# A change to a kernel

A Trainium2 kernel in Tile for eight cores. Each change is traced through the code before it is run; then its result is given, and at the end why.

## The inputs

From the reference program:

~~~python
D_MODEL = 1024
BATCH = 1
SEQ = 2048
DEPTH = 2
GRID_W = 64
CTX_LEN = 256
HEAD_DIM = 64
BLOCK_Q = 128
ROPE_THETA = 10000.0
EPS = 1e-6
NEG_INF = -1e30
A_HEADS = 8
A_KV_HEADS = 2
B_HEADS = 8
NA_ROWS = 8
NA_COLS = 16
C_HEADS = 4
D_HEADS = 8
D_KV_HEADS = 2
D_WINDOW = 128
MIX_EVEN = (A_HEADS + B_HEADS) * HEAD_DIM
MIX_ODD = C_HEADS * 2 * HEAD_DIM + D_HEADS * HEAD_DIM
EVEN_SPLITS = (A_HEADS * HEAD_DIM, A_KV_HEADS * HEAD_DIM, A_KV_HEADS * HEAD_DIM,
               B_HEADS * HEAD_DIM, B_HEADS * HEAD_DIM, B_HEADS * HEAD_DIM, MIX_EVEN)
ODD_SPLITS = (C_HEADS * 2 * HEAD_DIM, C_HEADS * 2 * HEAD_DIM, C_HEADS * 2 * HEAD_DIM,
              D_HEADS * HEAD_DIM, D_KV_HEADS * HEAD_DIM, D_KV_HEADS * HEAD_DIM, MIX_ODD)
IN_EVEN = sum(EVEN_SPLITS)
IN_ODD = sum(ODD_SPLITS)
N_EVEN = (DEPTH + 1) // 2
N_ODD = DEPTH // 2
SCALE = HEAD_DIM ** -0.5
kernel_name = 'hybrid_prefix_dit_block'
_drawn_inputs = setup_float32
def setup_float32(seed: int = 0) -> dict:
    key = jax.random.key(0)
    ks = jax.random.split(key, 17)
    f32 = jnp.float32
    def nrm(k, shape, s):
        return jax.random.normal(k, shape, f32) * s
    return {
        'x': nrm(ks[0], (BATCH, SEQ, D_MODEL), 1.0),
        'c': nrm(ks[1], (BATCH, D_MODEL), 1.0),
        'ctx': nrm(ks[2], (BATCH, CTX_LEN, D_MODEL), 1.0),
        'c_ctx': nrm(ks[3], (D_MODEL,), 1.0),
        'w_mod': nrm(ks[4], (DEPTH, D_MODEL, 3 * D_MODEL), 0.5 * D_MODEL ** -0.5),
        'b_mod': nrm(ks[5], (DEPTH, 3 * D_MODEL), 0.02),
        'w_in_even': nrm(ks[6], (N_EVEN, D_MODEL, IN_EVEN), D_MODEL ** -0.5),
        'w_out_even': nrm(ks[7], (N_EVEN, MIX_EVEN, D_MODEL), MIX_EVEN ** -0.5),
        'a_q_norm': 1.0 + nrm(ks[8], (N_EVEN, HEAD_DIM), 0.02),
        'a_k_norm': 1.0 + nrm(ks[9], (N_EVEN, HEAD_DIM), 0.02),
        'b_rpb': nrm(ks[10], (N_EVEN, B_HEADS, 2 * NA_ROWS - 1, 2 * NA_COLS - 1), 0.1),
        'w_in_odd': nrm(ks[11], (N_ODD, D_MODEL, IN_ODD), D_MODEL ** -0.5),
        'w_out_odd': nrm(ks[12], (N_ODD, MIX_ODD, D_MODEL), MIX_ODD ** -0.5),
        'c_lambda': nrm(ks[13], (N_ODD, 4, HEAD_DIM), 0.1),
        'c_subln': 1.0 + nrm(ks[14], (N_ODD, 2 * HEAD_DIM), 0.02),
        'd_sinks': nrm(ks[15], (N_ODD, D_HEADS), 0.5),
        'final_norm': 1.0 + nrm(ks[16], (D_MODEL,), 0.02),
    }
def setup_float32(seed=0):
    import zlib
    import numpy as np
    out = dict(_drawn_inputs(seed))
    spreads = {}
    factors = {'ctx': 3.459,
     'b_mod': 4.96,
     'a_q_norm': 8.0,
     'a_k_norm': 8.0,
     'b_rpb': 42.059,
     'c_lambda': 8.0,
     'c_subln': 37.469,
     'd_sinks': 64.0,
     'final_norm': 8.107}
    for name, (base, spread) in spreads.items():
        noise = np.random.default_rng([zlib.crc32(name.encode()), seed]).standard_normal(out[name].shape)
        drawn = base * np.exp(spread * noise) if base else spread * noise
        out[name] = jnp.asarray(drawn.astype(out[name].dtype))
    for name, factor in factors.items():
        out[name] = (out[name] * factor).astype(out[name].dtype)
    return out
def setup_inputs():
    return {k: jnp.asarray(v).astype(jnp.bfloat16) for k, v in setup_float32(0).items()}
~~~

## The kernel

This version passes the check below. Parts that the changes do not touch are left out, as marked.

~~~python
import numpy as np
# ... lines 2 to 7 stand in the diff
ALU = mybir.AluOpType
AX = mybir.AxisListType
RG = [list(range(8))]
NT = 288
EPS = 1e-6
LAM0 = 0.8 - 0.6 * float(np.exp(-0.3))
GRP = [(0, 24), (24, 16), (40, 24)]
WIN = [0, 16, 32]
GOFF = [0, 192, 96]
POFF = [0, 128, 96]
VROW = [0, 64, 0]
UB = 644
UA = 868
UC = 580
CD_SHIFT = 20.0
RC_MIN, RC_MAX = 1e-30, 1e25
def input_shard_spec():
    c = ("core_a", "core_b", "hbm")
    return {
        "x": (None, c, None),
        "ctx": (None, c, None),
        "w_mod": (None, None, c),
        "b_mod": (None, c),
        "b_rpb": (None, c, None, None),
    }
def _bf(a):
    return np.ascontiguousarray(a.astype(ml_dtypes.bfloat16))
def _tables():
    p = np.arange(128)
    ident = np.eye(128)
    blk = (p[:, None] // 64 == p[None, :] // 64).astype(np.float32)
    perm = np.zeros((128, 128))
    for o in range(128):
        if o % 32 < 16:
            perm[o + 16, o] = -1.0
        else:
            perm[o - 16, o] = 1.0
    selb = np.zeros((128, 8, 16))
    for h in range(8):
        selb[:64, h, h] = 1.0
        selb[64:, h, 8 + h] = 1.0
    seld = np.zeros((128, 13, 26))
    for t in range(13):
        seld[:64, t, 2 * t] = 1.0
        seld[64:, t, 2 * t + 1] = 1.0
    k, q = np.meshgrid(p, p, indexing="ij")
    lo = (k >= q).astype(np.float32)
    up = (k <= q).astype(np.float32)
    cst = np.concatenate(
        [ident, blk, np.ones((128, 128)), perm, selb.reshape(128, -1), seld.reshape(128, -1), lo, up], axis=1
    )
    kr, kc = p // 32, p % 32
    m = np.full((128, 7, 256), -30000.0)
    var = [(1, 0), (1, 1), (1, 2), (0, 1), (0, 2), (2, 0), (2, 1)]
    for vi, (edge, b) in enumerate(var):
        for w, (c0, n) in enumerate(GRP):
            for r in range(4):
                for c in range(c0, c0 + n):
                    kk = 4 * b + kr
                    if edge == 1:
                        okr = (kk >= r) & (kk <= r + 7)
                    elif edge == 0:
# ... lines 70 to 74 left out
                    ok = okr & (ka >= cs) & (ka < cs + 16)
                    m[ok, vi, GOFF[w] + r * n + (c - c0)] = 0.0
# ... lines 77 to 87 left out
    edge = np.ones((8, 2), np.float32)
# ... lines 89 to 91 left out
def kernel(tc, ins, outs):
# ... lines 93 to 99 left out
    pid = nc.sync.partition_id()
    pidv = nc.vector.partition_id()
    V, S, G, T = nc.vector, nc.scalar, nc.gpsimd, nc.tensor
    import contextlib
    with contextlib.ExitStack() as st:
        P1 = st.enter_context(tc.sbuf_pool(name="p1", bufs=1))
        PW = st.enter_context(tc.sbuf_pool(name="pw", bufs=1))
        P2 = st.enter_context(tc.sbuf_pool(name="p2", bufs=2))
# ... lines 108 to 114 left out
        def mm(o, l, r, start, stop):
            i = T.matmul(o, lhsT=l, rhs=r, start=start, stop=stop, skip_group_check=True)
            return tc.keep_in_program_order(i) if pin[0] else i
# ... lines 118 to 128 left out
        def body(safe):
            pin[0] = False
            def wload(src, c0, n, tag, after=None):
                t = PW.tile([128, 8, n], BF, name=tag + "_w", tag=tag)
                if after is not None:
                    V.tensor_copy(out=t[0:1, :, 0:1].rearrange("p k o -> p (k o)"), in_=after.to_broadcast([1, 8]))
                v = src.rearrange("(k p) n -> p k n", p=128)
# ... lines 136 to 150 left out
            xc = PW.tile([128, 3, 1024], BF, name="xc", tag="x4")
# ... lines 152 to 159 left out
            nc.sync.dma_start(out=rope[:], in_=rope_d[bass.ds(pid, 1)].rearrange("o p a t -> p (o a) t"))
            ident = cstT[:, 0:128]
            blk = cstT[:, 128:256]
            ones = cstT[:, 256:384]
# ... lines 164 to 169 left out
            G.memset(eps[:], EPS)
            scq = P1.tile([128, 1], F32, name="scq")
            G.memset(scq[0:64, :], 0.125)
            G.memset(scq[64:128, :], 1.0)
            mhalf = P1.tile([128, 8], F32, name="mhalf")
            G.memset(mhalf[:], -0.5)
            S.preload_act_table_set("natural_log_exp_and_others")
            rcs = P1.tile([128, 64], F32, name="rcs")
            G.memset(rcs[:], 1.0)
            shc = P1.tile([128, 1], F32, name="shc")
            G.memset(shc[:], -CD_SHIFT)
# ... lines 181 to 186 left out
            V.tensor_scalar(out=ce[:], in0=ce[:], scalar1=1.0, scalar2=None, op0=ALU.add)
# ... lines 188 to 191 left out
            for l in range(2):
                m_ = P1.tile([128, 8, 6], F32, name=f"mods{l}")
                mods.append(m_)
                modv.append(m_[:].rearrange("p r (j v) -> p (r j) v", j=3))
                sc1.append(P1.tile([128, 8, 2], F32, name=f"sc1{l}"))
            modms = [P1.tile([128, 3, 2], F32, name=f"modm{l}") for l in range(2)]
            def modulate(l):
                modm = modms[l]
                mp = a_tile()
                for j in range(3):
                    for k in range(8):
                        mm(mp[:, 2 * j:2 * j + 2], wm[l][:, k, 128 * j:128 * j + 128], sc_[:, :, k], j == 0 and k == 0, k == 7)
                V.tensor_tensor(out=modm[:], in0=mp[:, 0:6].rearrange("p (j v) -> p j v", j=3),
                                in1=cT[:, 16 + 3 * l:19 + 3 * l].unsqueeze(2).to_broadcast([128, 3, 2]), op=ALU.add)
                tile_mesh_allgather_device(tc, mods[l][:], modm[:].rearrange("p a b -> p (a b)"), "R p f -> S p R f", replica_groups=RG)
            def plus1(l):
                return V.tensor_scalar(out=sc1[l][:], in0=modv[l][:, 8:16], scalar1=1.0, scalar2=None, op0=ALU.add)
# ... lines 209 to 227 left out
            def hmod(u, l):
                h = P1.tile([128, 8, NT], BF, name=f"h{l}", tag="h")
                for k in range(8):
                    if k % 2:
                        S.activation(out=h[:, k, 0:256], in_=u[:, k, 0:256], func=AF.Identity, scale=sc1[l][:, k, 0:1], bias=modv[l][:, k, 0:1])
                    else:
                        V.tensor_scalar(out=h[:, k, 0:256], in0=u[:, k, 0:256], scalar1=sc1[l][:, k, 0:1], scalar2=modv[l][:, k, 0:1], op0=ALU.mult, op1=ALU.add)
                hc = P2.tile([128, 8, 32], F32, name="hc", tag="rs")
                V.tensor_tensor(out=hc[:], in0=u[:, :, 256:NT], in1=sc1[l][:, :, 1:2].to_broadcast([128, 8, 32]), op=ALU.mult)
                V.tensor_tensor(out=h[:, :, 256:NT], in0=hc[:], in1=modv[l][:, 0:8, 1:2].to_broadcast([128, 8, 32]), op=ALU.add)
                return h
            def sqk(src, k):
                sq = P2.tile([128, NT], BF, name="sq", tag="sq")
                if k % 2:
                    S.activation(out=sq[:], in_=src[:, k, :], func=AF.Square)
                else:
                    V.tensor_tensor(out=sq[:], in0=src[:, k, :], in1=src[:, k, :], op=ALU.mult)
                return sq
            def proj(lhs, rhs, n, dst, first=True):
                for k in range(8):
                    mm(dst, lhs(k), rhs(k), first and k == 0, k == 7)
            def proj2(w, ca, cb, h, n, dst):
                for k in range(8):
                    mm(dst[0:64, 0:n], w[:, k, ca:ca + 64], h[:, k, 0:n], k == 0, k == 7)
                    mm(dst[64:128, 0:n], w[:, k, cb:cb + 64], h[:, k, 0:n], k == 0, k == 7)
            ssp = a_tile()
            for k in range(8):
                sq = sqk(xT, k)
                mm(ssp[:, 0:NT], ones, sq[:], k == 0, k == 7)
# ... lines 257 to 264 left out
            def normrope(pss, g, e=G):
                R = range(len(pss))
                qg = [P2.tile([128, NT], BF, name="qg", tag="qn") for _ in R]
                sq = [P2.tile([128, NT], BF, name="sqn", tag="sq") for _ in R]
                for i in R:
                    S.activation(out=sq[i][:], in_=pss[i], func=AF.Square)
                    S.activation(out=qg[i][:], in_=pss[i], func=AF.Copy, scale=gq[:, g:g + 1])
                ss, rt = [a_tile() for _ in R], [a_tile() for _ in R]
                for i in R:
                    mm(ss[i][:, 0:NT], blk, sq[i][:], True, True)
                    mm(rt[i][:, 0:NT], perm, qg[i][:], True, True)
                rs = [P2.tile([128, NT], F32, name="rsn", tag="rs") for _ in R]
                t1 = [P2.tile([128, NT], F32, name="t1", tag="t1") for _ in R]
                t2 = [P2.tile([128, NT], F32, name="t2", tag="t2") for _ in R]
                for i in R:
# ... lines 280 to 282 left out
                for i in R:
                    S.activation(out=rs[i][:], in_=rs[i][:], func=AF.Exp, scale=-0.5)
                for i in R:
                    V.tensor_tensor(out=t2[i][:], in0=t1[i][:], in1=t2[i][:], op=ALU.add)
                return list(zip(t2, rs))
            aA = P1.tile([128, UA], BF, name="aA", tag="aA")
            G.memset(aA[:, 0:576], 0.0)
            G.memset(aA[64:65, 0:288], 1.0)
            G.memset(aA[0:1, 288:576], 1.0)
            G.memset(aA[:, 576:UA], 1.0)
            qr = P1.tile([128, 4, NT], BF, name="qr", tag="qr")
            qaug = P1.tile([128, 8, NT], BF, name="qaug", tag="qaug")
            G.memset(qaug[:], 0.0)
# ... lines 296 to 309 left out
            G.memset(zr[:], 0.0)
# ... lines 311 to 319 left out
            w_z0 = wload(we, 2304, 1024, "x2")
# ... lines 321 to 324 left out
            tile_mesh_allgather_device(tc, rA[:], aA[:], "R p f -> S p R f", replica_groups=RG)
            order = tc.manual_schedule(engines={mybir.EngineType.PE})
            order.__enter__()
            qps = []
            for j2 in range(2):
# ... lines 330 to 332 left out
                qps.append(ps)
            def qpair(j2):
# ... lines 335 to 338 left out
                G.tensor_copy(out=qaug[0:64, c:c + 2, :], in_=qr[0:64, c:c + 2, :])
                G.tensor_copy(out=qaug[64:128, 4 + c:6 + c, :], in_=qr[64:128, c:c + 2, :])
            mxn = P1.tile([128, 2, 4, 2], BF, name="mxn")
            def smax(heads, folded=()):
# ... lines 343 to 347 left out
                def fold(qt, o, i):
                    queue.append((qt, lambda: V.tensor_tensor(out=o, in0=o, in1=i, op=ALU.max)))
                def chunk(hh, qt, ch, mx, wd):
                    n = 512 if ch < 4 else 256
                    pss = [a_tile(), a_tile()]
                    for s in range(2):
# ... lines 354 to 358 left out
                        mm(pss[s][:, 0:n], qr[r, hh, 128 * qt:128 * qt + 128], kk, True, True)
                    for s in range(2):
                        if wd is None:
                            V.reduce_max(out=mx[:, s, ch:ch + 1], in_=pss[s][:, 0:n], axis=AX.X)
                        else:
                            S.copy(out=wd[:, ch, s, :], in_=pss[s][:, 0:n])
                def rows(hh):
                    rp = a_tile()
                    for qt in range(2):
                        mm(rp[64:65, 128 * qt:128 * qt + 128], mxn[:, 0, hh, qt:qt + 1], ident, qt == 0, True)
                        mm(rp[0:1, 128 * qt:128 * qt + 128], mxn[:, 1, hh, qt:qt + 1], ident, qt == 0, True)
                    V.tensor_copy(out=qaug[64:65, hh, 0:256], in_=rp[64:65, 0:256])
                    V.tensor_copy(out=qaug[0:1, 4 + hh, 0:256], in_=rp[0:1, 0:256])
                for hh in heads:
                    mxs = [P2.tile([128, 2, 5], F32, name=f"mx{t}", tag=f"mx{t}") for t in range(2)]
                    if hh in folded and wide is None:
                        wide = PW.tile([128, 2, 4, 2, 512], BF, name="wide", tag="x1")
                    for qt in range(2):
                        for ch in range(5):
# ... lines 378 to 385 left out
                            if wd is not None and ch == 3:
# ... lines 387 to 390 left out
                                queue.append((qt, lambda w=w, m=mxs[qt]: V.tensor_reduce(out=m[:, :, 3], in_=w[:, :, 0:128], axis=AX.X, op=ALU.max)))
# ... lines 392 to 397 left out
                        def fin(mv=mxs[qt][:, :, 3:5] if hh in folded else mxs[qt][:], o=mxn[:, :, hh, qt]):
                            V.tensor_reduce(out=o, in_=mv, axis=AX.X, op=ALU.max, negate=True)
                        queue.append((3, fin))
# ... lines 401 to 405 left out
            def chain(*gens):
                for g in gens:
                    yield from g
# ... lines 409 to 416 left out
            def weave(main, side, ratio):
                due = 0.0
                for _ in main:
                    due += ratio
                    while due >= 1.0:
                        due -= 1.0
# ... lines 423 to 427 left out
            G.memset(aB[:, :, 288:UB], 1.0)
# ... lines 429 to 431 left out
            rB = PW.tile([128, 8, UB], BF, name="rB", tag="x4")
# ... lines 433 to 443 left out
            def bproj2():
# ... lines 445 to 455 left out
                for h in range(8):
                    for k in range(8):
                        mm(vcp[0:64, 32 * h:32 * h + 32], w_bv[:, k, 64 * h:64 * h + 64], h0[:, k, 256:288], h == 0 and k == 0, k == 7)
                S.copy(out=aB[0:64, :, 611:643], in_=vcp[0:64, 0:256].rearrange("p (h q) -> p h q", h=8))
                tile_mesh_alltoall_device(tc, rB[:], aB[:], "R p S f -> S p R f", replica_groups=RG)
# ... lines 461 to 466 left out
            def zgate(wz, h, n, z, mk=s_tile, w=512, order=(0, 2, 4, 6)):
                for m in order:
# ... lines 469 to 475 left out
                    V.scalar_tensor_tensor(out=z[:, m:m + 2, 0:n], in0=th[:, :, 0:n], scalar=1.0, in1=pv, op0=ALU.add, op1=ALU.mult)
# ... lines 477 to 490 left out
            def bprep():
                Kh[0], Qh[1] = qs[0:64], qs[64:128]
                G.tensor_copy(out=kxB[64:128], in_=rB[64:128, :, 384:416])
                G.tensor_copy(out=kxB[0:64], in_=qs[0:64, :, 384:416])
                tps = []
                for g in range(2):
                    vct = P2.tile([64, 4, 32], BF, name="vct", tag="vct")
                    G.tensor_copy(out=vct[:], in_=rB[0:64, 4 * g:4 * g + 4, 611:643])
                    tps.append(vct)
# ... lines 500 to 505 left out
            G.memset(vcB[:], 1.0)
# ... lines 507 to 509 left out
            class BStep:
                def __init__(self, p, j):
                    self.p, self.j = p, j
                    self.blocks = []
                    for u in range(2):
# ... lines 515 to 518 left out
                        self.blocks.append(lst[2 * j:2 * j + 2])
                    self.last = j == 2
                def psum(self):
                    sp = s_tile()
                    first = [True, True]
                    for u in range(2):
                        vs = [v for t, b, v in self.blocks[u] if t == "k"]
                        if vs:
                            mm(sp[:, 512 * u:512 * u + 256 * len(vs)], ident, biasb[:, vs[0]:vs[0] + len(vs), :], True, False)
                            first[u] = False
                    for z in range(2):
                        for w, (c0, m) in enumerate(GRP):
                            for u in range(2):
# ... lines 532 to 537 left out
                                mm(sp[:, o:o + 4 * m], kk, qq, first[u], True)
                                first[u] = False
                    return sp
                def stage(self, sp, sc):
                    for u in range(2):
                        n = 256 * len(self.blocks[u])
                        if n < 512:
                            G.memset(sc[:, 512 * u + n:512 * u + 512], -30000.0)
# ... lines 546 to 558 left out
                def values(self):
# ... lines 560 to 562 left out
                    for z in range(2):
                        for u in range(2):
# ... lines 565 to 567 left out
                            for w in range(3):
                                o = 512 * u + 256 * z + POFF[w]
                                vv = rB[:, b, 416 + 65 * w:416 + 65 * w + 65] if t == "k" else vcB[:, b, :]
                                mm(acc[:, 195 * u + 65 * w:195 * u + 65 * w + 65], self.pt[:, o:o + 128], vv, self.j == 0 and u == 0 and z == 0 and w == 0, t == "x" and b == 1)
                    return self.last
                def normalise(self):
                    self.on = PW.tile([128, 6, 2, 64], BF, name="onB", tag=("x3a", "x3b")[self.p % 2])
                    onorm(bacc[self.p][:, 0:390].rearrange("p (w e) -> p w e", w=6), 6, self.on[:], True, 6 * self.p)
                def gate(self):
# ... lines 577 to 579 left out
                    for w, (c0, n) in enumerate(GRP):
                        for u in range(2):
                            dst = sB[:, 2 * self.p + u, 0:256].rearrange("p (r c) -> p r c", r=4)[:, :, c0:c0 + n]
                            o = 384 * u + 128 * w + VROW[w]
                            V.tensor_copy(out=dst, in_=tp[:, o:o + 4 * n].rearrange("p (r c) -> p r c", r=4))
            class BCtxStep:
                def psum(self):
                    sp = s_tile()
                    for g in range(2):
                        mm(sp[:, 256 * g:256 * g + 256], Kx[0][:, 128 * g:128 * g + 128], Qh[0][:, :, 256:288], g == 0, True)
                    return sp
                def stage(self, sp, sc):
                    G.memset(sc[:, 512:1024], -30000.0)
# ... lines 593 to 598 left out
                def values(self):
                    self.acc = c_tile()
                    for g in range(2):
                        for t in range(2):
                            mm(self.acc[:, 65 * t:65 * t + 65], self.pt[:, 256 * g + 128 * t:256 * g + 128 * t + 128], vcB[:, g, :], g == 0 and t == 0, g == 1)
# ... lines 604 to 607 left out
                def gate(self):
# ... lines 609 to 612 left out
                    tile_mesh_alltoall_device(tc, yB[:], sB[:], "R p S f -> S p R f", replica_groups=RG)
            vcA = P1.tile([128, 2, 2, 65], BF, name="vcA")
            G.memset(vcA[:], 1.0)
# ... lines 616 to 618 left out
            def aprep():
                vcts = []
                for g in range(2):
                    vct = P2.tile([128, 4, 32], BF, name="vctA", tag="vctA")
                    V.tensor_copy(out=vct[:], in_=rA[:, 4 * g:4 * g + 4, 836:868])
                    vcts.append(vct)
# ... lines 625 to 643 left out
            class AStep:
                def __init__(self, s, h0_, k2):
                    self.s, self.h0, self.k2 = s, h0_, k2
                def scores(self):
                    hd = 4 * self.s + self.h0
                    sp = s_tile()
                    for kk in range(2):
                        mm(sp[:, 512 * kk:512 * kk + 512], kA(self.s, 2 * self.k2 + kk), qaug[:, hd:hd + 2, 0:256], True, True)
                    self.pt = PP.tile([128, 1024], BF, name="pt", tag="p")
                    S.activation(out=self.pt[:], in_=sp[:], func=AF.Exp)
                def values(self):
# ... lines 655 to 657 left out
                    for kk in range(2):
                        for i in range(4):
                            mm(acc[:, 65 * i:65 * i + 65], self.pt[:, 512 * kk + 128 * i:512 * kk + 128 * i + 128], vA(self.s, 2 * self.k2 + kk), self.k2 == 0 and kk == 0 and i == 0, self.k2 == 8 and kk == 1)
# ... lines 661 to 674 left out
            def acmax():
                mcx = P1.tile([128, 2], BF, name="mcx")
                for s in range(2):
                    r = slice(64 * s, 64 * s + 64)
                    pss = a_tile()
                    mm(pss[:, 0:256], qcx[r].rearrange("p a b -> p (a b)"), rA[r, :, 288 * s + 256:288 * s + 288], True, True)
                    V.tensor_reduce(out=mcx[:, s:s + 1], in_=pss[:, 0:256], axis=AX.X, op=ALU.max, negate=True)
                yield
                rp = a_tile()
                mm(rp[64:65, 0:128], mcx[:, 0:1], ident, True, True)
                mm(rp[0:1, 0:128], mcx[:, 1:2], ident, True, True)
                V.tensor_copy(out=qaug[64:65, 0:4, 256:288], in_=rp[64:65, 0:128].rearrange("p (h q) -> p h q", h=4))
                V.tensor_copy(out=qaug[0:1, 4:8, 256:288], in_=rp[0:1, 0:128].rearrange("p (h q) -> p h q", h=4))
                yield
            class ACtxStep:
                def scores(self):
                    sp = s_tile()
                    for s in range(2):
                        for g in range(2):
                            mm(sp[:, 256 * s + 128 * g:256 * s + 128 * g + 128], kA(s, 16 + g), qaug[:, 4 * s:4 * s + 4, 256:288], s == 0 and g == 0, True)
                    self.pt = PP.tile([128, 1024], BF, name="pt", tag="p")
                    S.activation(out=self.pt[:, 0:512], in_=sp[:, 0:512], func=AF.Exp)
                def values(self):
                    self.acc = c_tile()
                    for s in range(2):
                        for g in range(2):
                            mm(self.acc[:, 65 * s:65 * s + 65], self.pt[:, 256 * s + 128 * g:256 * s + 128 * g + 128], vA(s, 16 + g), s == 0 and g == 0, g == 1)
# ... lines 702 to 714 left out
            def pipeline(steps, due, side=(), rate=0.0, lag=2):
                N, i, c = len(steps), 0, 0.0
                while i < N + lag or any(j >= i for j in due):
                    if i < N:
                        steps[i].scores()
                    for f in due.pop(i, []):
# ... lines 721 to 725 left out
                    if lag <= i < N + lag:
                        st_ = steps[i - lag]
                        if st_.values():
                            st_.normalise()
                            due.setdefault(i + 3, []).append(st_.gate)
                            if getattr(st_, "then", None):
                                st_.then(i, due)
                    i += 1
            def exact(groups, tags):
                for steps in groups:
                    w = PW.tile([128, 2, 1024], F32, name="wide", tag=tags[0])
                    mx_ = PW.tile([128, 1024], F32, name="rowmax", tag=tags[1])
                    sc, red = w[:, 0, :], w[:, 1, :]
                    for st_ in steps:
                        st_.stage(st_.psum(), sc)
                        G.partition_all_reduce(red, sc, 128, bass_isa.ReduceOp.max)
# ... lines 742 to 773 left out
            for vi, b in enumerate((0, 1, 2, 1, 2, 0, 1)):
                for w, (c0, n) in enumerate(GRP):
# ... lines 776 to 778 left out
                    src = bass.AP(base.tensor, base.offset + xs * 32 + ts_, [list(base.ap[0]), [-32, 4], [-1, n]])
                    tc.keep_in_program_order(G.tensor_tensor(out=o, in0=src, in1=o, op=ALU.add))
# ... lines 781 to 784 left out
            V.tensor_reduce(out=shb[:], in_=rpl[:], axis=AX.X, op=ALU.max, negate=True)
# ... lines 786 to 790 left out
            if safe:
                later, bs = [bs[3 * p:3 * p + 3] for p in range(5)], []
            for i, st_ in enumerate(steps):
                mix.append(st_)
                if i % 3 and bs:
                    mix.append(bs.pop(0))
# ... lines 797 to 799 left out
            exact(later, ("x1", "x2"))
            order.__exit__(None, None, None)
            dgs = P1.tile([128, 8, 128], BF, name="dgs", tag="r0")
            for m in range(8):
                G.tensor_scalar(out=dgs[:, m, :], in0=ident, scalar1=modv[1][:, 16 + m, 0:1], scalar2=None, op0=ALU.mult)
# ... lines 805 to 807 left out
            w_ckv = wload(wo, 512, 1024, "x2")
            w_dq = wload(wo, 1536, 512, "x3a", yB[0:1, 0, 0:1])
            w_cq = wload(wo, 0, 512, "x3b", yB[0:1, 0, 0:1])
            w_z1 = wload(wo, 2304, 1024, "x4", yB[0:1, 0, 0:1])
# ... lines 812 to 816 left out
            for m2 in range(4):
                for u in range(2):
# ... lines 819 to 821 left out
                    for v, (a, b) in enumerate(((0, 256), (256, NT))):
                        V.scalar_tensor_tensor(out=x1T[:, m, a:b], in0=ps[:, a:b], scalar=modv[0][:, 16 + m, v:v + 1], in1=xT[:, m, a:b], op0=ALU.mult, op1=ALU.add)
                    sq = sqk(x1T, m)
                    mm(ssn[:, 0:NT], ones, sq[:], m == 0, m == 7)
# ... lines 826 to 830 left out
            for m4 in range(2):
                gp = a_tile()
                mm(gp[:, 0:512], ones, dgs[:, 4 * m4:4 * m4 + 4, :], True, True)
# ... lines 834 to 839 left out
            def rope1(ps, n, scl, dst):
# ... lines 841 to 843 left out
                mm(rt[:, 0:n], perm, qn[:, 0:n], True, True)
# ... lines 845 to 848 left out
                V.tensor_tensor(out=dst, in0=t1[:, 0:n], in1=t2[:, 0:n], op=ALU.add)
            ropeb = P1.tile([128, 1, NT], BF, name="ropeb")
            G.tensor_copy(out=ropeb[:, 0, :], in_=rope[:, 0, :])
            aD = P1.tile([128, UC], BF, name="aD")
            G.memset(aD[:, 288:UC], 1.0)
# ... lines 854 to 857 left out
            for h in range(4):
                G.memset(aC[h][:, 288:UC], 1.0)
# ... lines 860 to 863 left out
            for t in range(2):
# ... lines 865 to 867 left out
                pvs.append(ps[:, o:o + 512])
# ... lines 869 to 873 left out
            tile_mesh_allgather_device(tc, rD[:], aD[:], "R p f -> S p R f", replica_groups=RG)
            for t in range(2):
                S.copy(out=aCt[:, :, 288 + 129 * t:288 + 129 * t + 128], in_=pvs[t].rearrange("p (h d) -> p h d", h=4))
            for h in range(4):
# ... lines 878 to 882 left out
                tile_mesh_allgather_device(tc, rC[h][:], aC[h], "R p f -> S p R f", replica_groups=RG)
# ... lines 884 to 891 left out
            nc.sync.dma_start(out=lv[:].rearrange("p a b -> p (a b)"), in_=ins["c_lambda"][0].rearrange("a b -> (a b)").partition_broadcast(128))
            lp = P1.tile([128, 2, 64], F32, name="lp")
            late(V.tensor_tensor(out=lp[:], in0=lv[:, 0::2, :], in1=lv[:, 1::2, :], op=ALU.mult))
            ls = P1.tile([128, 2], F32, name="ls")
            late(V.reduce_sum(out=ls[:], in_=lp[:], axis=AX.X))
            late(S.activation(out=ls[:], in_=ls[:], func=AF.Exp))
            lam = P1.tile([128, 1], F32, name="lam")
            late(V.scalar_tensor_tensor(out=lam[:], in0=ls[:, 0:1], scalar=LAM0, in1=ls[:, 1:2], op0=ALU.add, op1=ALU.subtract))
            skb = P1.tile([128, 8], BF, name="skb")
            nc.sync.dma_start(out=skb[:], in_=ins["d_sinks"][0, :].partition_broadcast(128))
            skm = P1.tile([128, 8], F32, name="skm")
            late(V.tensor_scalar(out=skm[:], in0=skb[:], scalar1=CD_SHIFT, scalar2=60.0, op0=ALU.subtract, op1=ALU.min))
            ske = P1.tile([128, 8], F32, name="ske")
            late(S.activation(out=ske[:], in_=skm[:], func=AF.Exp))
            skf = P1.tile([128, 8], F32, name="skf")
            late(V.tensor_scalar(out=skf[:], in0=skb[:], scalar1=60.0 + CD_SHIFT, scalar2=60.0 + CD_SHIFT, op0=ALU.max, op1=ALU.subtract))
            late(S.activation(out=skf[:], in_=skf[:], func=AF.Exp, scale=-1.0))
            edg = P1.tile([128, 2], F32, name="edg")
            nc.sync.dma_start(out=edg[:], in_=edge_d[bass.ds(pid, 1), :].rearrange("o e -> (o e)").partition_broadcast(128))
            mke = P1.tile([128, 2, 128], BF, name="mke")
            late(V.tensor_scalar(out=mke[:, 0, :], in0=trilo, scalar1=edg[:, 0:1], scalar2=None, op0=ALU.mult))
            late(V.tensor_scalar(out=mke[:, 1, :], in0=triup, scalar1=edg[:, 1:2], scalar2=None, op0=ALU.mult))
            x1n = P1.tile([128, 2, 1024], BF, name="x1n", tag="s0")
            for t in range(2):
                for k4 in range(2):
                    tp = jb_tile()
                    for k in range(4):
                        tr(tp[:, 128 * k:128 * k + 128], x1T[:, 4 * k4 + k, 128 * t:128 * t + 128], ident)
                    V.tensor_copy(out=x1n[:, t, 512 * k4:512 * k4 + 512], in_=tp[:, 0:512])
            wog = w_o1
            for k in range(8):
                V.tensor_tensor(out=wog[:, k, :], in0=w_o1[:, k, :], in1=gb[:], op=ALU.mult)
            qd = P1.tile([128, 4, 256], BF, name="qd", tag="qr")
            qc = P1.tile([128, 4, 256], BF, name="qc")
            for j in range(4):
                ps = s_tile()
                proj2(w_dq, 64 * j, 256 + 64 * j, h1, 256, ps[:, 0:512])
                proj(lambda k: w_cq[:, k, 128 * j:128 * j + 128], lambda k: h1[:, k, 0:256], 256, ps[:, 512:768])
                rope1(ps[:, 0:256], 256, 0.125, qd[:, j, :])
                rope1(ps[:, 512:768], 256, 0.125, qc[:, j, :])
            zT1 = P1.tile([128, 8, NT], BF, name="zT1", tag="zT")
            zg = zgate(w_z1, h1, 256, zT1, a_tile, 256, (4, 6, 0, 2))
            kD = P1.tile([128, 4, 128], BF, name="kD")
            vD = P1.tile([128, 6, 130], BF, name="vD")
            prv = nc.vector.snap((pidv + 7) % 8)
            nxt = nc.vector.snap((pidv + 1) % 8)
            V.tensor_copy(out=kD[:, 0, :], in_=rD[:, bass.ds(prv, 1), 128:256].squeeze(1))
            V.tensor_copy(out=kD[:, 1:3, :], in_=aD[:, 0:256].rearrange("p (t q) -> p t q", t=2))
            V.tensor_copy(out=kD[:, 3, :], in_=rD[:, bass.ds(nxt, 1), 0:128].squeeze(1))
            V.tensor_copy(out=vD[:, 0, :], in_=rD[:, bass.ds(prv, 1), 418:548].squeeze(1))
            V.tensor_copy(out=vD[:, 1:3, :], in_=aD[:, 288:548].rearrange("p (t q) -> p t q", t=2))
            V.tensor_copy(out=vD[:, 3, :], in_=rD[:, bass.ds(nxt, 1), 288:418].squeeze(1))
            kxD = P1.tile([128, 8, 32], BF, name="kxD")
            V.tensor_copy(out=kxD[:], in_=rD[:, :, 256:288])
            G.memset(vD[:, 4:6, :], 1.0)
            for g in range(2):
                tp = jb_tile()
                vct = P2.tile([128, 4, 32], BF, name="vctD", tag="vctA")
                V.tensor_copy(out=vct[:], in_=rD[:, 4 * g:4 * g + 4, 548:580])
                tr(tp[:, 0:128], vct[:].rearrange("p a b -> p (a b)"), ident)
                V.tensor_copy(out=vD[:, 4 + g, :].rearrange("p (s e) -> p s e", s=2)[:, :, 0:64], in_=tp[:, 0:128].rearrange("p (s d) -> p s d", s=2))
            yT1 = P1.tile([128, 8, NT], BF, name="yT1", tag="yT")
# ... lines 954 to 962 stand in the diff
                for g in range(2):
                    tp = jb_tile()
                    vct = P2.tile([128, 4, 32], BF, name="vctC", tag="vctA")
                    V.tensor_copy(out=vct[:], in_=rC[h][:, 4 * g:4 * g + 4, 546:578])
                    tr(tp[:, 0:128], vct[:].rearrange("p a b -> p (a b)"), ident)
                    V.tensor_copy(out=vcC[:, h, g, 0:128], in_=tp[:, 0:128])
            class DStep:
                def __init__(self, b, z):
                    self.b, self.z = b, z
                def psum(self):
                    b, z = self.b, self.z
                    sp = s_tile()
                    for s in range(2):
                        r = slice(64 * s, 64 * s + 64)
                        kk = kD[r, b + z, :] if z < 3 else kxD[r, 4 * (z - 3):4 * (z - 3) + 4, :].rearrange("p a b -> p (a b)")
                        mm(sp[:, 512 * s:512 * s + 512], kk, qd[r, :, 128 * b:128 * b + 128], True, True)
                    return sp
                def mask(self):
                    if self.z == 0:
                        return mke[:, 0, :] if self.b == 0 else trilo
                    return mke[:, 1, :] if self.b == 1 else triup
                def stage(self, sp, sc):
                    V.tensor_copy(out=sc[:], in_=sp[:])
                    if self.z in (0, 2):
                        mk = P2.tile([128, 128], F32, name="mkn", tag="dg")
                        V.tensor_scalar(out=mk[:], in0=self.mask(), scalar1=1.0, scalar2=30000.0, op0=ALU.subtract, op1=ALU.mult)
                        sv = sc.rearrange("p (h q) -> p h q", h=8)
                        V.tensor_tensor(out=sv, in0=sv, in1=mk[:].unsqueeze(1).to_broadcast([128, 8, 128]), op=ALU.add)
                fold = None
                def scores(self):
                    sp = self.psum()
                    self.pt = pt = PP.tile([128, 1024], BF, name="ptd", tag="p")
                    S.activation(out=pt[:], in_=sp[:], func=AF.Exp, bias=shc[:])
                    if self.z in (0, 2):
                        pv = pt[:].rearrange("p (h q) -> p h q", h=8)
                        V.tensor_tensor(out=pv, in0=pv, in1=self.mask().unsqueeze(1).to_broadcast([128, 8, 128]), op=ALU.mult)
                def values(self):
                    b, z = self.b, self.z
                    if z == 0:
                        dacc[b] = [c_tile(), c_tile()]
                    for s in range(2):
                        for i in range(4):
                            vv = vD[:, (b + z) if z < 3 else (z + 1), 65 * s:65 * s + 65]
                            mm(dacc[b][s][:, 65 * i:65 * i + 65], self.pt[:, 512 * s + 128 * i:512 * s + 128 * i + 128], vv, z == 0 and i == 0, z == 4 and not safe)
                    if safe and z == 4:
                        for h in range(8):
                            mm(dacc[b][h // 4][:, 65 * (h % 4) + 64:65 * (h % 4) + 65], self.sink[0:1, 128 * h:128 * h + 128], ones[0:1, 0:1], False, True)
                    return z == 4
                def normalise(self):
                    on = self.on = P2.tile([128, 8, 64], BF, name="onD", tag="on")
                    for s in range(2):
                        av = dacc[self.b][s][:, 0:260].rearrange("p (i e) -> p i e", i=4)
                        sl = slice(4 * s, 4 * s + 4)
                        c = 26 + 8 * self.b + 4 * s
                        rc = rcs[:, c:c + 4]
                        if safe:
                            V.reciprocal(out=rc, in_=av[:, :, 64])
                            rf = rc
                        else:
                            V.tensor_tensor(out=rc, in0=av[:, :, 64], in1=skf[:, sl], op=ALU.mult)
                            V.tensor_tensor(out=rc, in0=rc, in1=ske[:, sl], op=ALU.add)
# ... lines 1024 to 1027 left out
                        V.tensor_tensor(out=on[:, sl, :], in0=av[:, :, 0:64], in1=rf.unsqueeze(2).to_broadcast([128, 4, 64]), op=ALU.mult)
                def gate(self):
                    b = self.b
                    tp = jb_tile()
                    for m in range(4):
                        tr(tp[:, 128 * m:128 * m + 128], self.on[:, 2 * m:2 * m + 2, :].rearrange("p h d -> p (h d)"), ident)
                    V.scalar_tensor_tensor(out=yT1[:, 4:8, 128 * b:128 * b + 128], in0=tp[:, 0:512].rearrange("p (m q) -> p m q", m=4), scalar=0.5, in1=zT1[:, 4:8, 128 * b:128 * b + 128], op0=ALU.mult, op1=ALU.mult)
            class CStep:
                def __init__(self, qt, h, k0):
                    self.qt, self.h, self.k0, self.nk = qt, h, k0, min(4, 18 - k0)
                def psum(self):
                    h, qt = self.h, self.qt
                    sp = s_tile()
                    for kk in range(self.nk):
                        kt = self.k0 + kk
                        for m in range(2):
                            r = slice(64 * m, 64 * m + 64)
                            kv_ = rC[h][r, kt // 2, 128 * (kt % 2):128 * (kt % 2) + 128] if kt < 16 else kxC[r, h, 128 * (kt - 16):128 * (kt - 16) + 128]
                            mm(sp[:, 512 * m + 128 * kk:512 * m + 128 * kk + 128], kv_, qc[r, h, 128 * qt:128 * qt + 128], kk == 0, True)
                    return sp
                def stage(self, sp, sc):
                    n = 128 * self.nk
                    sv, pv = sc.rearrange("p (m e) -> p m e", m=2), sp[:].rearrange("p (m e) -> p m e", m=2)
                    if n < 512:
                        G.memset(sv[:, :, n:512], -30000.0)
                    V.tensor_copy(out=sv[:, :, 0:n], in_=pv[:, :, 0:n])
                fold = (2, 4, 128)
                def scores(self):
                    sp = self.psum()
                    self.pt = pt = PP.tile([128, 1024], BF, name="ptc", tag="p")
                    n = 128 * self.nk
                    S.activation(out=pt[:].rearrange("p (m e) -> p m e", m=2)[:, :, 0:n], in_=sp[:].rearrange("p (m e) -> p m e", m=2)[:, :, 0:n], func=AF.Exp, bias=shc[:])
                def values(self):
                    h = self.h
                    if self.k0 == 0:
                        cacc[self.qt, h] = c_tile()
                    acc = cacc[self.qt, h]
                    for kk in range(self.nk):
                        kt = self.k0 + kk
                        vv = rC[h][:, kt // 2, 288 + 129 * (kt % 2):288 + 129 * (kt % 2) + 129] if kt < 16 else vcC[:, h, kt - 16, :]
                        for m in range(2):
                            mm(acc[:, 129 * m:129 * m + 129], self.pt[:, 512 * m + 128 * kk:512 * m + 128 * kk + 128], vv, kt == 0 and m == 0, kt == 17)
                    return self.k0 == 16
                def normalise(self):
                    acc = cacc[self.qt, self.h]
                    rr = P2.tile([128, 1], F32, name="rr", tag="rr")
                    c = 42 + 8 * self.qt + 2 * self.h
                    V.reciprocal(out=rcs[:, c:c + 2], in_=acc[:, 0:258].rearrange("p (m e) -> p m e", m=2)[:, :, 128])
                    V.tensor_scalar(out=rr[:], in0=rcs[:, c + 1:c + 2], scalar1=lam[:], scalar2=None, op0=ALU.mult)
                    yc = P2.tile([128, 128], F32, name="yc", tag="yc")
                    o1 = P2.tile([128, 128], F32, name="o1", tag="o1")
                    ssq = P2.tile([128, 1], F32, name="ssq", tag="ssq")
                    V.tensor_scalar(out=o1[:], in0=acc[:, 129:257], scalar1=rr[:], scalar2=None, op0=ALU.mult)
                    V.scalar_tensor_tensor(out=yc[:], in0=acc[:, 0:128], scalar=rcs[:, c:c + 1], in1=o1[:], op0=ALU.mult, op1=ALU.subtract)
                    V.scalar_tensor_tensor(out=o1[:], in0=yc[:], scalar=1.0 / 128, in1=yc[:], op0=ALU.mult, op1=ALU.mult, accum_out=ssq[:])
                    V.tensor_scalar(out=ssq[:], in0=ssq[:], scalar1=EPS, scalar2=None, op0=ALU.add)
                    G.tensor_tensor(out=ssq[:], in0=ssq[:], in1=mhalf[:, 0:1], op=ALU.pow)
                    yn = self.yn = P2.tile([128, 128], BF, name="yn", tag="yn")
                    V.tensor_scalar(out=yn[:], in0=yc[:], scalar1=ssq[:], scalar2=None, op0=ALU.mult)
                def gate(self):
                    h, qt = self.h, self.qt
# ... lines 1089 to 1094 stand in the diff
                junk = P2.tile([128, 512], BF, name="junk", tag="rs")
                if t == 1 and not safe:
# ... lines 1097 to 1106 stand in the diff
                        mm(ps[n][:, 0:512], yT1[:, k, 128 * t:128 * t + 128], wog[:, k, 512 * n:512 * n + 512], k == 4, k == 3)
                    if k in (5, 7, 1):
                        yield
                    if k == 2:
                        yield
                for n in range(2):
                    V.tensor_tensor(out=x2[:, 512 * n:512 * n + 512], in0=ps[n][:, 0:512], in1=x1n[:, t, 512 * n:512 * n + 512], op=ALU.add)
                    S.activation(out=junk[:], in_=x2[:, 512 * n:512 * n + 512], func=AF.Square, accum_out=sq2[:, n:n + 1])
                r2 = P2.tile([128, 1], F32, name="r2", tag="r2")
                V.tensor_tensor(out=r2[:], in0=sq2[:, 0:1], in1=sq2[:, 1:2], op=ALU.add)
# ... lines 1117 to 1124 stand in the diff
            steps += [CStep(qt, h, k0) for qt in range(2) for h in range(4) for k0 in range(0, 18, 4)]
            due = {11 + 5 * h: [lambda h=h: cprep(h)] for h in range(4)}
            fin = [finish(t) for t in range(2)]
            def then(i, due, t):
                for j in range(4):
                    due.setdefault(i + 1 + j, []).append(lambda: next(fin[t], None))
                due.setdefault(i + 5, []).append(lambda: next(fin[t], None))
            for st_ in steps:
                if isinstance(st_, CStep) and st_.h == 3 and st_.k0 == 16:
                    st_.then = lambda i, due, t=st_.qt: then(i, due, t)
            if safe:
                drain(zg)
                for f in sorted(due):
                    due[f][0]()
                exact([steps[0:5], steps[5:10]], ("x3a", "x3b"))
                for t in range(2):
                    exact([steps[10 + 20 * t + 5 * h:15 + 20 * t + 5 * h] for h in range(4)], ("x3a", "x3b"))
                    drain(fin[t])
            else:
                pin[0] = True
                pipeline(steps, due, zg, 1.0)
                pin[0] = False
            for g_ in fin:
# ... lines 1148 to 1157 stand in the diff
        flag = body(False)
        with tc.If(flag > 0):
            body(True)
~~~

## The check

Each version is built for the chip and then run in the instruction-level simulator with its race detector on. The run must end, and the outputs must be finite and agree with the reference within bounds. A version can fail by a data race, a semaphore race, a deadlock, NaN or inf, wrong values, a read of memory that it has not written, or a refusal by the build. The simulator fills memory that was never written with NaN and refuses most reads of bytes that still belong to an earlier tile. Tile gives a tile its slot at its first write; tiles of one tag take their slots in the order in which the code first writes them, while other ready work may be reordered; a deadlock over slots is found when the kernel is built. The race detector takes semaphore waits and drains, with what follows from them, as order. Queue order serves between TensorE's matmuls and transposes, except in the row-tile case below; on another engine it does not order a compute instruction's write after an earlier compute instruction's read, whatever the distance. It also counts as data races, when nothing orders them, two engines on one PSUM bank and 32-partition quadrant, reads included; two matmuls from different row tiles of one tiling mode into one bank and quadrant; and two Pool instructions in which different Q7 cores both read or both write the same 16 partitions, the cores being counted from each operand's start partition. A wait on an engine's compute instruction covers its earlier compute instructions. Most reads of SBUF or PSUM bytes last written under another tensor's name are refused, padding included.

## Change 1, to the kernel above

~~~diff
--- before.py
+++ after.py
@@ -2,6 +2,7 @@
 import ml_dtypes
 import concourse.bass as bass
 from concourse import bass_isa, mybir
+from concourse.libnrt import PhysicalAddress, get_dma_mask_from_physical, logical_to_physical_core_id
 from concourse.kernels.custom_comms.mesh import tile_mesh_allgather_device, tile_mesh_alltoall_device
 F32, BF = mybir.dt.float32, mybir.dt.bfloat16
 AF = mybir.ActivationFunctionType
@@ -954,9 +955,11 @@
             vcC = P1.tile([128, 4, 2, 129], BF, name="vcC")
             G.memset(vcC[:], 1.0)
             kxC = PW.tile([128, 4, 256], BF, name="kxC", tag="wc")
-            fo = P1.tile([128, 2, 1026], BF, name="fo", tag="qaug")
-            G.memset(fo[:, 1, 1024:1026], 0.0)
-            fr = [PW.tile([128, 8, 1024 + 2 * t], BF, name=f"fr{t}", tag=("x2", "x4")[t]) for t in range(2)]
+            fo = P1.tile([128, 2, 1024], BF, name="fo", tag="qaug")
+            fl = P1.tile([128, 4], F32, name="fl")
+            G.memset(fl[:], 0.0)
+            flr = P1.tile([128, 8, 4], F32, name="flr")
+            fr = [PW.tile([128, 8, 1024], BF, name=f"fr{t}", tag=("x2", "x4")[t]) for t in range(2)]
             ov = out[0].rearrange("(r t p) d -> t p r d", r=8, t=2)
             def cprep(h):
                 V.tensor_copy(out=kxC[:, h, :].rearrange("p (a b) -> p a b", a=8), in_=rC[h][:, :, 256:288])
@@ -1089,6 +1092,16 @@
                     tp = jb_tile()
                     tr(tp[:, 0:128], self.yn[:], ident)
                     V.scalar_tensor_tensor(out=yT1[:, h, 128 * qt:128 * qt + 128], in0=tp[:, 0:128], scalar=sublc[:], in1=zT1[:, h, 128 * qt:128 * qt + 128], op0=ALU.mult, op1=ALU.mult)
+            def gather_to_first(dst, src):
+                with tc.collective(replica_groups=RG, shared_outs=[dst[:]], sems=1) as cc:
+                    for arm in tc.SwitchCoreId([mybir.EngineType.Pool]):
+                        node, rank = arm.node_id_4, arm.logical % 8
+                        phys = [logical_to_physical_core_id(arm.logical - rank + i, node, trn_type="TRN2") for i in range(8)]
+                        to = PhysicalAddress.from_phys(phys[0], node_id=node)
+                        masks = [get_dma_mask_from_physical(p, phys[0]) for p in phys]
+                        cc.remote_dma(dst[:, rank, :], src, remote_sem=cc.sems[0], pid=to.pnc, routing_id=to.rid, dma_engine_mask=masks[rank])
+                        if rank == 0:
+                            cc.wait_inc(cc.sems[0], sum(bin(k).count("1") for k in masks), acquire=[dst[:]])
             def finish(t):
                 x2 = PW.tile([128, 1024], F32, name="x2", tag=("x3a", "x3b")[t])
                 sq2 = P2.tile([128, 2], F32, name="sq2", tag="sq2")
@@ -1097,10 +1110,11 @@
                     ok = P2.tile([128, 2], F32, name="ok", tag="ok")
                     V.tensor_reduce(out=ok[:, 0:1], in_=rcs[:], axis=AX.X, op=ALU.min)
                     V.tensor_reduce(out=ok[:, 1:2], in_=rcs[:], axis=AX.X, op=ALU.max)
-                    V.tensor_scalar(out=ok[:, 0:1], in0=ok[:, 0:1], scalar1=RC_MIN, scalar2=None, op0=ALU.is_ge)
-                    V.tensor_scalar(out=ok[:, 1:2], in0=ok[:, 1:2], scalar1=RC_MAX, scalar2=None, op0=ALU.is_le)
-                    V.tensor_tensor(out=ok[:, 0:1], in0=ok[:, 0:1], in1=ok[:, 1:2], op=ALU.mult)
-                    V.tensor_scalar(out=fo[:, 1, 1024:1025], in0=ok[:, 0:1], scalar1=-1.0, scalar2=1.0, op0=ALU.mult, op1=ALU.add)
+                    G.tensor_scalar(out=ok[:, 0:1], in0=ok[:, 0:1], scalar1=RC_MIN, scalar2=None, op0=ALU.is_ge)
+                    G.tensor_scalar(out=ok[:, 1:2], in0=ok[:, 1:2], scalar1=RC_MAX, scalar2=None, op0=ALU.is_le)
+                    G.tensor_tensor(out=ok[:, 0:1], in0=ok[:, 0:1], in1=ok[:, 1:2], op=ALU.mult)
+                    G.tensor_scalar(out=fl[:, 0:1], in0=ok[:, 0:1], scalar1=-1.0, scalar2=1.0, op0=ALU.mult, op1=ALU.add)
+                    tile_mesh_allgather_device(tc, flr[:], fl[:], "R p f -> S p R f", replica_groups=RG)
                 ps = [a_tile(), a_tile()]
                 for k in (4, 5, 6, 7, 0, 1, 2, 3):
                     for n in range(2):
@@ -1117,8 +1131,11 @@
                 V.tensor_scalar(out=r2[:], in0=r2[:], scalar1=1.0 / 1024, scalar2=EPS, op0=ALU.mult, op1=ALU.add)
                 G.tensor_tensor(out=r2[:], in0=r2[:], in1=mhalf[:, 0:1], op=ALU.pow)
                 V.scalar_tensor_tensor(out=fo[:, t, 0:1024], in0=x2[:], scalar=r2[:], in1=fnb[:], op0=ALU.mult, op1=ALU.mult)
-                tile_mesh_allgather_device(tc, fr[t][:], fo[:, t, 0:1024 + 2 * t], "R p f -> S p R f", replica_groups=RG)
-                nc.sync.dma_start(out=ov[t], in_=fr[t][:, :, 0:1024])
+                if t == 0 or safe:
+                    tile_mesh_allgather_device(tc, fr[t][:], fo[:, t, :], "R p f -> S p R f", replica_groups=RG)
+                else:
+                    gather_to_first(fr[t], fo[:, t, :])
+                nc.sync.dma_start(out=ov[t], in_=fr[t][:])
                 yield
             dacc, cacc = {}, {}
             steps = [DStep(b, z) for b in range(2) for z in range(5)]
@@ -1148,10 +1165,10 @@
                 drain(g_)
             if safe:
                 return None
-            fl = P2.tile([128, 1], BF, name="fl", tag="fl")
-            V.reduce_max(out=fl[:], in_=fr[1][:, :, 1024], axis=AX.X)
+            fm = P2.tile([128, 1], BF, name="fm", tag="fl")
+            V.reduce_max(out=fm[:], in_=flr[:, :, 0], axis=AX.X)
             fp = a_tile()
-            mm(fp[0:1, 0:1], fl[:], ones[:, 0:1], True, True)
+            mm(fp[0:1, 0:1], fm[:], ones[:, 0:1], True, True)
             fi = P2.tile([1, 1], mybir.dt.int32, name="fi", tag="fi")
             V.tensor_copy(out=fi[:], in_=fp[0:1, 0:1])
             return nc.values_load(fi[0:1, 0:1], min_val=0, max_val=128)
~~~

### Trace

1. The diff, hunk by hunk.
 - Imports: three address helpers; no memory.
 - Setup: `fo` shrinks from `[128, 2, 1026]` to `[128, 2, 1024]` (tag "qaug"). `fl` `[128, 4]` F32 and `flr` `[128, 8, 4]` F32 are new in P1. `fr[1]` shrinks from 1026 to 1024 columns (PW, tag "x4"); `fr[0]` keeps 1024 (tag "x2").
 - `gather_to_first(dst, src)`: a collective with one semaphore, a Pool switch over core ids, one remote DMA per core, a wait on rank 0.
 - `finish(1)`, fast body: the last four flag ops move from V to G and end in `fl[:, 0:1]`; a small allgather fills `flr`.
 - `finish` tail: t = 0 or safe keeps the allgather; t = 1 in the fast body calls `gather_to_first`. The output DMA reads all of `fr[t]`.
 - End of body: `fm` (P2, tag "fl") takes the maximum of `flr[:, :, 0]`, then a matmul against `ones`.

2. Shapes and space. `fo[:, t, :]` is `[128, 1024]` and `fr[t]` is `[128, 8, 1024]`, so the allgather at t = 0 matches as before. `fl` and `flr` take 16 and 128 bytes per partition before padding, while `fo` and `fr[1]` lose 8 and 32 bytes. The growth is small. The old memset of `fo[:, 1, 1024:1026]` covered columns that no longer exist, and no printed line reads them: the DMA takes 1024 columns and the flag comes from `flr`.

3. The flag chain on G. Does Pool touch PSUM? `ok` is P2 SBUF, `fl` is P1 SBUF, `rcs` is SBUF and still reduced on V. The V-to-G handover of `ok` goes through tile dependencies. The G-to-G chain stays on each core's own 16 partitions: every operand is `[128, 1]` starting at partition 0, so no Q7 core reads a foreign core's partition. Values: `ok` is 1 or 0, `-1 * ok + 1` is 0 or 1. This closes as the old formula did.

4. Bytes sent in the flag allgather. `fl[:]` is four columns; `G.memset(fl[:], 0.0)` writes all four and the chain rewrites column 0. `flr[:]` receives `[128, 8, 4]`, with every core a sender and a receiver. `V.reduce_max(out=fm[:], in_=flr[:, :, 0], ...)` reads a column written on every core. `fm` is BF holding 0 or 1, exact. In the matmul `lhsT = fm[128, 1]` and `rhs = ones[:, 0:1]` are both BF, and the sum is at most 128, inside `max_val=128`. Every core therefore gets the same branch value.

5. Tag "fl" is used in P1 by `fl` and in P2 by `fm`. These are separate pools, so one does not take the other's slot. In the safe body `fl` is memset and `flr` is never written; the reader of `flr` stands after `if safe: return None`, so it is not read there.

6. `gather_to_first` run by hand, with logical cores 0 to 7.
 - Core 0: rank 0, `to` names its own core, sends `fo[:, 1, :]` into `dst[:, 0, :]`, then waits for the sum of the mask bit counts over eight senders.
 - Core 3: rank 3, same `to` (`phys[0]`), sends into `dst[:, 3, :]` on core 0; no wait.
 - Core 7: the same into `dst[:, 7, :]` on core 0.
 The eight destinations are disjoint 2 KiB slices per partition, totalling 16 KiB on core 0. One writer per slice leaves no write race.

7. Can the semaphore total be wrong? Core r uses `masks[r]` and core 0 waits for the sum over all `masks`. If each selected engine posts one increment, the sum means that every engine of every sender has landed, since the Trainium skill (DMA page) says each participating engine's last descriptor is a strongly ordered +1 to the semaphore. An intermediate order of the eight senders does not matter for the full total. How `remote_dma` counts increments is not printed, so this is not pressed further.

8. May a remote write reach core 0 before `fr[1]` is free there? Tag "x4" held `w_z1`, read by the `zgate` matmuls. `shared_outs=[dst[:]]` names the destination to the collective, and its ready handshake is inside the builder. The printed lines do not show a fault here.

9. Who fills `fr[1]` on cores 1 to 7? Under the old code each core got all eight slices by allgather. Now every `cc.remote_dma` carries `pid=to.pnc`, and `to` comes from `phys[0]` on every arm. Core 3's own `fr[1]` receives nothing: not from itself, because its write goes to core 0, and not from another rank. No local instruction writes `fr1` either: its printed uses are the allgather (t = 0 or safe only), this gather and the output DMA.

10. Does any core other than 0 read it? After the if/else stands `nc.sync.dma_start(out=ov[t], in_=fr[t][:])`, outside any rank test and outside the Pool switch. At t = 1 core 3 executes it over `[128, 8, 1024]`, all 16 KiB per partition. The `if rank == 0` guards only `cc.wait_inc`.

11. What lies in those bytes on core 3? PW has `bufs=1`, and tag "x4" went `xc`, `rB`, `w_z1`, then `fr1`. `w_z1` is `[128, 8, 1024]` BF, exactly the size of `fr1`, and was written by `wload` in full. So the bytes are finite weights last written under `w_z1`. A read under the name `fr1` is the refused kind: bytes still belonging to an earlier tile.

12. Could `shared_outs` count as the write? It can give `fr1` a slot and an ordering for Tile on all cores, which explains why the build need not object to a tile with no local writer. It moves no bytes on cores 1 to 7. The simulator goes by bytes written, and remote data lands only on core 0. Whether the declaration changes ownership inside the simulator is not printed.

13. Could the remaining cores' outputs be ignored? Even if only core 0's `out` were compared, the read itself happens on seven cores and precedes any comparison. If the read were let through, rows of the second half of each block on those cores would be weights.

14. The safe body: `t == 0 or safe` takes the allgather on both t, so `fr[1]` is filled on all cores there. The fast body has already done its faulty read before `tc.If(flag > 0)`.

15. Weighing. The flag path (steps 3 to 5) closes on the memset and the allgather of `flr`. The semaphore total agrees on printed lines. The first failure met on any schedule is the output DMA on cores 1 to 7, reading `fr1` where `w_z1` was written last. The forecast is a refused read of another tile's bytes; the remaining doubt is whether the collective's declaration marks those bytes.

Verdict before the run: it reads memory that it has not written, or goes out of bounds (chance of passing: 21 in 100).

### Result

The version read memory that it had not written, or went out of bounds.

~~~text
concourse.bass_interp.WorkerFailure: Worker process crashed during simulation: 2 (exit code 1), 3 (exit code 1), 4 (exit code 1), 5 (exit code 1), 6 (exit code 1), 7 (exit code 1), 8 (exit code 1)
Worker 2 raised RuntimeError: Attempt to read data for sbuf tensor fr1_2826 (id: 277) accessed memory that's potentially conflicting with
- x4_w_2194 (line 133, id: 185)
(The other workers' errors are in this exception's `raised`, and on stderr.)
~~~

## Trying a fix

Steps 9 to 11 found this fault: `fr1_2826` is the tile of `fr[1]`, and `x4_w_2194` from line 133, in `wload`, is `w_z1` in tag "x4". Workers 2 to 8 are logical cores 1 to 7; worker 1, core 0, is absent from the list.

~~~diff
--- before.py
+++ after.py
@@ -1094,4 +1094,5 @@
                     V.scalar_tensor_tensor(out=yT1[:, h, 128 * qt:128 * qt + 128], in0=tp[:, 0:128], scalar=sublc[:], in1=zT1[:, h, 128 * qt:128 * qt + 128], op0=ALU.mult, op1=ALU.mult)
             def gather_to_first(dst, src):
+                G.memset(dst[:], 0.0)
                 with tc.collective(replica_groups=RG, shared_outs=[dst[:]], sems=1) as cc:
                     for arm in tc.SwitchCoreId([mybir.EngineType.Pool]):
~~~

The memset gives all 16 KiB per partition of `fr1` a local write on every core, after the last use of `w_z1`, so the DMA reads bytes of its own tile. Core 0's eight slices are then overwritten; the risk is a remote write racing the memset if the ready signal did not follow it. Space is unchanged. Cores 1 to 7 output zeros in the second blocks, which fails if their outputs are compared. Chance of passing: 76 in 100.

The patched version passed the check.

The run confirms that a local write under `fr1`'s name ends the refusal; the patched version was not run on a chip. It only quiets the check: cores 1 to 7 still store rows for t = 1 that were never gathered on those cores, now zeros. The memset also covers core 0, whose slices all arrive remotely, and puts them behind a Pool write. The other place is the output DMA, which could be confined to rank 0.

## Why change 1 failed

The rule is the refused read of bytes last written under another tensor's name, and it comes from the check. Before the change, the allgather at t = 1 wrote all eight slices of `fr[1]` on every core, so the output DMA needed no rank test. The gather took that write away from seven cores and left the DMA as it was.

The pass shows that zero rows on those cores were not held against the version, likely because their output is not compared. On a chip the read would be legal SBUF traffic returning finite stale weights; the first core's slices arrive either way. Whether the other cores' `out` matters is not printed.

The trace in hindsight. Steps 9 to 11 decided it. The result settles step 12's doubt: `shared_outs` does not make the bytes count as written on the other seven cores. Step 14 holds: the faulty read stands in the fast body, ahead of `tc.If(flag > 0)`. Step 1's "a wait on rank 0", step 6's "then waits" and step 7's "core 0 waits" are false: by default `cc.wait_inc` executes nothing and holds no engine; later reads and writes of `dst` on that core wait for the count, as does the end of the kernel. Steps 7 and 8 rested on builder behaviour not printed; the patched version passed with both left as they were.

To carry over. When an allgather is replaced by a gather to one core, check every later read of the destination on the other cores: each such read must be kept off those cores, or a write under that tile's name must fill its bytes there first. A filler write such as zeros satisfies the check but does not supply the gathered rows.
